# A change to a kernel

A Trainium2 kernel in Tile. Each change is traced through the code before it is run; then its result is given, and at the end why.

## The inputs

From the reference program:

~~~python
D_MODEL = 1024
BATCH = 1
SEQ = 1024
DEPTH = 1
GRID_W = 64
CTX_LEN = 256
N_DIR = 2
RET_HEADS = 4
RET_DK = 128
RET_DV = 128
RET_WIDTH = RET_HEADS * RET_DV
RET_CHUNK = 128
RWKV_HEADS = 8
RWKV_N = 64
RWKV_WIDTH = RWKV_HEADS * RWKV_N
DECAY_LORA = 32
AAA_LORA = 32
GATE_LORA = 96
D_FF = 2816
N_MOD = 9
ROPE_BASE = 10000.0
NORM_EPS = 1e-6
RET_GN_EPS = 1e-5
RWKV_GN_EPS = 64e-5
IN_SPLITS = (RET_WIDTH, 2 * RET_WIDTH, 3 * RET_WIDTH, 4 * RET_WIDTH,
             4 * RET_WIDTH + RWKV_WIDTH, 4 * RET_WIDTH + 2 * RWKV_WIDTH, 4 * RET_WIDTH + 3 * RWKV_WIDTH,
             4 * RET_WIDTH + 3 * RWKV_WIDTH + D_MODEL)
IN_WIDTH = 4 * RET_WIDTH + 3 * RWKV_WIDTH + 2 * D_MODEL
kernel_name = 'hybrid_retention_rwkv7_macaron_dit'
_first_inputs = setup_inputs
_narrow_inputs = setup_inputs
~~~

## The kernel

This version passes the check below. Parts that the changes do not touch are left out, as marked.

~~~python
import math
from contextlib import ExitStack
import numpy as np
import concourse.bass as bass
import concourse.tile as tile
from concourse import mybir
from concourse.masks import make_identity
from concourse._compat import with_exitstack
F32 = mybir.dt.float32
F32R = mybir.dt.float32r
AF = mybir.ActivationFunctionType
ALU = mybir.AluOpType
PSUM = bass.MemoryType.PSUM
P = 128
D = 1024
KT = 8
TL = 1024
# ... lines 18 to 23 left out
class Kern:
# ... lines 25 to 42 left out
    def unit(self, src, shape=1):
# ... lines 44 to 47 left out
        for i in range(self.parts):
# ... lines 49 to 53 left out
            s = slice(i * n, (i + 1) * n)
            nc.scalar.activation(hi[:, s], raw, AF.Copy)
# ... lines 56 to 59 left out
    def mm3(self, ps, w, ws, x, xs, start, stop, full=None):
        mm = self.nc.tensor.matmul
        xs = (full, xs) if full else xs
        mm(ps, w[0][:, ws], x[0][xs], start=start, stop=False)
        mm(ps, w[0][:, ws], x[1][xs], start=False, stop=False)
        mm(ps, w[1][:, ws], x[0][xs], start=False, stop=stop)
    def proj(self, ps, w, u, n):
        for k in range(KT):
            self.mm3(ps, w, slice(k * P, (k + 1) * P), u, (slice(None), k, slice(0, n)), k == 0, k == KT - 1)
    def bcast_rows(self, r, nb, pp, tag="nps"):
        rb = pp.tile([P, 512], F32, tag=tag, name="nrb")[:, :nb * P]
        for j in range(nb):
            self.nc.tensor.matmul(rb[:, j * P:(j + 1) * P], r[:, j:j + 1].to_broadcast([P, P]), self.ident, start=True, stop=True)
# ... lines 73 to 86 left out
        ps = pp.tile([P, 512], F32, tag=tag, name="nps")
# ... lines 88 to 93 left out
    def modulate(self, h, u, c0, n, rb, sc, sh, pool, nt=4):
        nc = self.nc
        for k in range(KT):
# ... lines 97 to 99 left out
            if k % 2:
                nc.scalar.activation(t, t, AF.Identity, bias=sh[:, k:k + 1])
                nc.scalar.activation(hi, t, AF.Copy)
                nc.gpsimd.tensor_tensor(out=lo, in0=t, in1=hi.bitcast(F32), op=ALU.subtract)
            else:
                nc.scalar.activation(hi, t, AF.Identity, bias=sh[:, k:k + 1])
                nc.vector.scalar_tensor_tensor(out=lo, in0=t, scalar=sh[:, k:k + 1], in1=hi.bitcast(F32), op0=ALU.add, op1=ALU.subtract)
    def columns(self, names, pool, pp, eng, tag):
# ... lines 108 to 111 left out
        for nm, n in names:
            ap = self.a[nm]
# ... lines 114 to 117 left out
        ps = pp.tile([P, 512], F32, tag="tp", name="vps")
        nc.tensor.transpose(ps[:, :rows], t[:rows, :], self.ident[:rows, :rows])
        v = self.keep.tile([P, rows], F32, tag=tag, name=tag)
        nc.vector.tensor_copy(out=v, in_=ps[:, :rows])
        r = 0
        for nm, n in names:
            self.vec[nm] = v[:, r:r + n]
            r += n
    def mod_first(self, pool, pm, pp, between):
        nc = self.nc
        ps = [pm.tile([P, 512], F32, tag="modr%d" % j, name="modr%d" % j) for j in range(4)]
# ... lines 129 to 136 left out
        for j in range(4):
# ... lines 138 to 140 left out
            else:
                nc.scalar.activation(to, ps[j][:2, :], AF.Copy)
        pt = pp.tile([P, 512], F32, tag="tp", name="modt")
        for m in range(16):
            nc.tensor.transpose(pt[:, 2 * m:2 * m + 2], rows[m // 8][:, m % 8 * P:m % 8 * P + P], self.ident[:2, :2])
        return self.mod_out(0, pt, 2), self.mod_out(1, pt[:, 16:], 2)
    def mod_out(self, ch, ps, nv):
        nc = self.nc
        out = []
        for v in range(nv):
            o = self.keep.tile([P, 8], F32, tag="mod%d_%d" % (ch, v), name="mod%d_%d" % (ch, v))
            nc.vector.tensor_tensor(out=o, in0=ps[:, v:v + 2 * 8:2], in1=self.vec["b_mod"][:, ch * 8:(ch + 1) * 8], op=ALU.add)
            out.append(o)
        return out
    def mod_dve(self, ch, nv, pool, pp, tag):
        nc = self.nc
        st = {}
        def piece(hf):
            if hf == 0:
                st["ps"] = pp.tile([P, 512], F32, tag=tag, name="modps")
            ps = st["ps"]
# ... lines 162 to 179 left out
    def scale_of(self, g, m, name):
        o = self.keep.tile([P, 8], F32, tag=name, name=name)
        self.nc.vector.scalar_tensor_tensor(out=o, in0=m, scalar=1.0, in1=g, op0=ALU.add, op1=ALU.mult)
        return o
    def ffn(self, ctx, u, h, groups, wg, wu, wd, gates, G, extra=(), done=None, cut=512, two=False, **where):
        nc, tc = self.nc, self.tc
        hp = ctx.enter_context(tc.tile_pool(name="hid", bufs=G + 1, **where))
# ... lines 187 to 191 left out
        def hidden(g_, u_, grp):
# ... lines 193 to 201 left out
            nc.scalar.activation(hh, s, AF.Copy)
# ... lines 203 to 205 left out
        def down(fs, grp, o=0, w=None):
            c0, n, v = grp
            w = w or n
            for m in range(KT):
                ps = pd.tile([P, 512], F32, tag="psd", name="psd")[:, :w]
                for i, (wd_, hid) in enumerate(fs):
                    self.mm3(ps, wd_, slice(m * P, (m + 1) * P), hid, slice(o, o + w), i == 0, i == len(fs) - 1, full=slice(None))
# ... lines 213 to 232 left out
        after = []
# ... lines 234 to 255 left out
    def start(self, ctx, h, u):
# ... lines 257 to 262 left out
        self.cs = self.keep.tile([P, KT, 2], F32, tag="cs", name="cs")
        nc.scalar.activation(self.cs[:, :, 0], self.vec["c"], AF.Silu)
        nc.scalar.activation(self.cs[:, :, 1], self.vec["c_ctx"], AF.Silu)
        ssq = {c0: sp.tile([P, 4], F32, tag="ssq%d" % c0, name="ssq", bufs=1)[:, :n // P] for c0, n, v in GROUPS}
        def tokens(c0, j):
# ... lines 268 to 273 left out
            for half in range(2):
                ps = pp.tile([P, 512], F32, tag="tp", name="xps")
                for k in range(4):
                    kk = half * 4 + k
                    nc.tensor.transpose(ps[:, k * P:(k + 1) * P], xt[:, kk * P:(kk + 1) * P], self.ident)
                to, of = h[:, half * 4:half * 4 + 4, tb * P:(tb + 1) * P], ps.rearrange("p (k t) -> p k t", k=4)
                if half:
                    nc.vector.tensor_copy(out=to, in_=of)
                else:
                    nc.scalar.activation(to, of, AF.Copy)
# ... lines 284 to 291 left out
        scs = [self.scale_of(self.vec["g_ffn1"], m1[v], "sc1_%d" % v) for v in range(2)]
# ... lines 293 to 297 left out
        self.columns([("rwkv_mu_rkv", 12), ("rwkv_mu_x", 24), ("rwkv_w0", 8), ("rwkv_a0", 8), ("rwkv_k_k", 4), ("rwkv_k_a", 4),
                   ("rwkv_r_k", 4), ("rwkv_ln_w", 4), ("rwkv_ln_b", 4)], sp, pp, nc.scalar, "vec1")
    def ffn1(self, ctx, h, u, done):
        nc, tc, a = self.nc, self.tc, self.a
        gates, now = [], []
        sx = ctx.enter_context(ExitStack())
        def pools(name, bufs):
            now[:] = [sx.enter_context(tc.tile_pool(name=name, bufs=bufs, side="right")), sx.enter_context(tc.tile_pool(name=name + "p", bufs=1, space=PSUM, side="right"))]
        def swap():
            sx.close()
            pools("n2", 1)
        pools("modp", 3)
        def gate1():
            for p in self.mod_dve(2, 2, *now, "mps"):
                p()
            for v in range(2):
                g = self.keep.tile([P, 8], F32, tag="g1_%d" % v, name="g1_%d" % v)
                nc.vector.tensor_scalar(out=g, in0=self.mods[2][v], scalar1=0.5, scalar2=None, op0=ALU.mult)
                gates.append(g)
        side = [gate1]
        for ch in range(3, 9):
            side += self.mod_dve(ch, 2 if ch < 5 else 1, *now, "mps")
        side.append(swap)
        self.ffn(ctx, u, h, GROUPS, a["ffn1_w_gate"][0], a["ffn1_w_up"][0], a["ffn1_w_down"][0], lambda: gates, 1, side, lambda c0, n: done(*now, c0, n), two=True)
LAT = ((0, 512), (512, 512))
ALL = ((0, 512), (512, 512), (1024, 256))
TURN = (ALL[0], ALL[2], ALL[1])
# ... lines 325 to 330 stand in the diff
        self.dram = {}
    def scratch(self, ctx):
        pool = ctx.enter_context(self.tc.tile_pool(name="dram", bufs=1, space=bass.MemoryType.DRAM))
        for nm, shape in (("h", [P, KT, TL]), ("r", [4, P, TL]), ("k", [4, P, T]), ("v", [4, P, T]), ("kk", [4, P, T]), ("wah", [P, T]), ("wal", [P, T]), ("na0", [4, P, T]), ("na1", [4, P, T]), ("td0", [4, P, T]), ("td1", [4, P, T]),
                          ("g", [4, P, TL]), ("q", [4, P, TL]), ("rk", [4, P, T]), ("rv", [4, P, T]), ("sg", [4, P, TL]),
                          ("gret", [KT, P, TL]), ("grw", [KT, P, TL])):
            self.dram[nm] = pool.tile(shape, F32, tag=nm, name="d_" + nm)
        for i in range(2):
            self.dram["u", i] = pool.tile([P, KT, T], F32, tag="u%d" % i, name="d_u%d" % i)
        for p in range(8):
            for nm, shape in (("bv", [4, P, P]), ("y", [P, 512]), ("rw", [4, P, P])):
                self.dram[nm, p] = pool.tile(shape, F32, tag=nm + str(p), name="d_" + nm + str(p))
    def split(self, hi, lo, src, eng=None):
        nc = self.nc
        nc.scalar.activation(hi, src, AF.Copy)
        (eng or nc.vector).tensor_tensor(out=lo, in0=src, in1=hi.bitcast(F32), op=ALU.subtract)
    def zero_pads(self, pad):
        nc = self.nc
        nc.gpsimd.memset(pad[:, 0:1], 0.0)
        nc.gpsimd.memset(pad[:, TL + 1:TL + 3], 0.0)
        nc.gpsimd.memset(pad[:, PADW - 1:PADW], 0.0)
    def lora(self, u, pool, pp, pk):
        nc, K, a = self.nc, self.K, self.a
        late = []
        mx = K.vec["rwkv_mu_x"]
        for part in range(2):
# ... lines 357 to 359 left out
            if part == 0:
                for z in range(2):
                    for i, nm in enumerate(("rwkv_w1", "rwkv_a1")):
                        c0 = i * 64 + z * 32
                        nc.sync.dma_start(out=raw[:, :, c0:c0 + 32], in_=a[nm][0, z].rearrange("(k p) c -> p k c", p=P))
# ... lines 365 to 375 left out
            for w, nm in ((wa, "a"), (wb, "b")):
# ... lines 377 to 380 left out
            def pr(ps, w, c0, n):
                for k in range(KT):
                    us = (slice(None), k, slice(0, n))
                    nc.tensor.matmul(ps, w[0][:, k], u[c0][0][us], start=k == 0, stop=False)
                    nc.tensor.matmul(ps, w[0][:, k], u[c0][1][us], start=False, stop=False)
                    nc.tensor.matmul(ps, w[1][:, k], u[c0][0][us], start=False, stop=k == KT - 1)
            if part == 0:
                w2 = self.lora_weights(pool)
            pad = pool.tile([P, PADW], F32, tag="pad", name="lpad")[:ncol]
            self.zero_pads(pad)
            for c0, n in groups:
                ps = pp.tile([P, 512], F32, tag="mm", name="lps")[:ncol, :n]
                pr(ps, sp[1], c0, n)
                nc.scalar.activation(pad[:, pcol(c0):pcol(c0) + n], ps, AF.Copy)
# ... lines 395 to 399 left out
            for c0, n in groups:
                ps = pp.tile([P, 512], F32, tag="mm", name="lps")[:ncol, :n]
# ... lines 402 to 404 left out
                nc.vector.tensor_tensor(out=t, in0=pad[:, q0 - 1:q0 - 1 + n], in1=pad[:, q0 + 1:q0 + 1 + n], op=ALU.add)
                nc.vector.tensor_tensor(out=t, in0=t, in1=ps, op=ALU.add)
                if part == 0:
                    nc.scalar.activation(t[:64], t[:64], AF.Tanh)
# ... lines 409 to 417 left out
                def out(c0=c0, n=n, th=th, tl=tl):
                    for hp in range(4):
                        ps = pk.tile([P, 512], F32, tag="kk", name="gps")
                        hs = slice(hp * P, (hp + 1) * P)
# ... lines 422 to 424 left out
                        nc.scalar.activation(o, ps, AF.Copy)
# ... lines 426 to 428 left out
    def lora_weights(self, pool):
        nc, v = self.nc, self.K.vec
        w2 = pool.tile([96, 4, 512], F32R, tag="l2w", name="l2w", bufs=1)
        for q in range(4):
            src = self.a["rwkv_w2" if q < 2 else "rwkv_a2"][0, q % 2]
            raw = pool.tile([P, 512], F32, tag="lt", name="l2r")[:96]
            for b in range(3):
                nc.sync.dma_start(out=raw[32 * b:32 * b + 32], in_=src)
            nc.scalar.activation(w2[:, q], raw, AF.Copy)
            nc.gpsimd.tensor_tensor(out=w2[64:, q], in0=raw[64:], in1=w2[64:, q].bitcast(F32), op=ALU.subtract)
        self.hw0 = pool.tile([P, 16], F32, tag="hw0", name="hw0", bufs=1)
        for j, nm in enumerate(("rwkv_w0", "rwkv_a0")):
            nc.vector.tensor_scalar(out=self.hw0[:, 8 * j:8 * j + 8], in0=v[nm], scalar1=0.5, scalar2=None, op0=ALU.mult)
        self.turns = ["lraw", "lwa", "lwb"]
        return w2
    def lora_out(self, c0, n, w2, pool, pk):
        nc = self.nc
        st = {}
        def piece(q):
            if q == 0:
                st["x"] = pool.tile([96, 4, 512], F32R, tag="l2x", name="l2x", bufs=1)[:, :, :n]
                for b, s in enumerate("hlh"):
                    src = self.dram["wa" + s].rearrange("(q p) t -> p q t", p=32)[:, :, c0:c0 + n]
                    nc.sync.dma_start(out=st["x"][32 * b:32 * b + 32].bitcast(F32), in_=src)
            dst = self.dram[("td", "na")[q // 2] + str(q % 2)]
            for h0 in (0, 2):
                self.turns = self.turns[1:] + self.turns[:1]
                o = pool.tile([P, KT, P], F32, tag=self.turns[0], name="l2o", bufs=1).rearrange("p k c -> p (k c)").rearrange("p (h t) -> p h t", h=2)[:, :, :n]
                for j in range(2):
# ... lines 458 to 464 stand in the diff
        return [lambda q=q: piece(q) for q in range(4)]
    def rkv(self, u, pool, pp, pk):
        nc, K, a = self.nc, self.K, self.a
        mu = K.vec["rwkv_mu_rkv"]
        om = K.keep.tile([P, 12], F32, tag="om", name="om")
        nc.vector.tensor_scalar(out=om, in0=mu, scalar1=-1.0, scalar2=1.0, op0=ALU.mult, op1=ALU.add)
        hm = K.keep.tile([P, 12], F32, tag="hm", name="hm")
        nc.vector.tensor_scalar(out=hm, in0=mu, scalar1=0.5, scalar2=None, op0=ALU.mult)
        late = []
        def heads(j, nm, hps):
            groups = LAT if j == 0 else ALL
            ws = [K.cols(a["w_in"][0], 2048 + 512 * j + hp * P) for hp in hps]
            pads = [pool.tile([P, PADW], F32, tag="pad", name="rpad") for hp in hps]
            for pad in pads:
                self.zero_pads(pad)
            for c0, n in groups:
                for w, pad in zip(ws, pads):
                    ps = pp.tile([P, 512], F32, tag="mm", name="rps")[:, :n]
                    K.proj(ps, w, u[c0], n)
                    nc.scalar.activation(pad[:, pcol(c0):pcol(c0) + n], ps, AF.Copy)
                    for x in late[:1 + (len(late) > 99)]:
                        late.remove(x)
                        x()
            for hp, pad in zip(hps, pads):
                s = pool.tile([P, T], F32, tag="rs", name="rs", bufs=3)
                c = j * 4 + hp
# ... lines 491 to 499 stand in the diff
        for hps in (0, 1), (2, 3):
            heads(1, "k", hps)
        late += self.lora(u, pool, pp, pk)
        for j, nm in ((2, "v"), (0, "r")):
            for hp in range(4):
                heads(j, nm, (hp,))
        for x in late:
            x()
    def unit_keys(self, hp, k, pool, pp):
        nc, K = self.nc, self.K
        kc = K.vec["rwkv_k_k"][:, hp:hp + 1]
        for c0, n in ALL:
            ks = k[:, c0:c0 + n]
            sq, x, y = (pool.tile([P, 512], F32, tag="kk%d" % i, name="kk%d" % i, bufs=1)[:, :n] for i in range(3))
            nc.scalar.activation(sq, ks, AF.Square, scale=kc)
            ps = pp.tile([P, 512], F32, tag="kk", name="kkps")[:, :n]
            nc.tensor.matmul(ps, self.cst["blk"], sq, start=True, stop=True)
            nc.vector.tensor_scalar(out=x, in0=ps, scalar1=1e-24, scalar2=None, op0=ALU.max)
            nc.scalar.activation(sq, x, AF.Sqrt)
            nc.vector.reciprocal(out=y, in_=sq)
            nc.vector.tensor_tensor(out=sq, in0=y, in1=y, op=ALU.mult)
            nc.vector.tensor_tensor(out=x, in0=sq, in1=x, op=ALU.mult)
            nc.vector.tensor_scalar(out=x, in0=x, scalar1=-0.5, scalar2=1.5, op0=ALU.mult, op1=ALU.add)
# ... lines 523 to 534 left out
        ps = pp.tile([P, 512], F32, tag="f", name="fps")[:, :n]
        self.K.proj(ps, self.K.cols(self.a["w_in"][0], col), u, n)
        return ps
    def qkvg(self, u, pool, pp):
        nc, a = self.nc, self.a
        for c0, n, u in self.groups(TURN, u, True):
            lat = c0 < TL
            if lat:
# ... lines 543 to 546 left out
            for hd in range(4):
                for i, nm in enumerate(("q", "rk", "rv", "sg")):
                    if i in (0, 3) and not lat:
# ... lines 550 to 552 left out
                    if i == 3:
                        nc.scalar.activation(t, ps, AF.Tanh, scale=0.5)
                        nc.vector.scalar_tensor_tensor(out=t, in0=t, scalar=1.0, in1=ps, op0=ALU.add, op1=ALU.mult)
                    else:
                        nc.scalar.activation(t, ps, AF.Copy)
                    if i < 2 and lat:
# ... lines 559 to 565 left out
                    nc.sync.dma_start(out=self.dram[nm][hd, :, c0:c0 + n], in_=t)
    def gates(self, u, pool, pp):
        for c0, n, u in self.groups(LAT[::-1], u, True):
            for m0, nm in ((3584, "gret"), (4608, "grw")):
                for m in range(8):
                    ps = self.block(u, n, m0 + m * P, pp)
                    g = pool.tile([P, 512], F32, tag="gs", name="gs")
                    self.nc.scalar.activation(g, ps, AF.Tanh, scale=0.5)
                    self.nc.sync.dma_start(out=self.dram[nm][m, :, c0:c0 + n], in_=g)
def host_consts():
# ... lines 576 to 593 left out
    for z in range(2):
        ta, tr = (t if z == 0 else 63 - t), t
        ja, jr = (j if z == 0 else 63 - j), j
        for e in range(2):
            A, R = slice(ab(e), ab(e) + 64), slice(64 - ab(e), 128 - ab(e))
            for rows, js in ((A, ja), (R, jr)):
                msk[rows, z, e, A] = (js < ta) if z == 0 else (js > ta)
                msk[rows, z, e, R] = (js <= tr) if z == 0 else (js > tr)
    return {"cos": cos, "sin": sin, "idx": idx, "dqe": np.ascontiguousarray(dqe), "dif": dif, "tri": tri, "blk": blk, "msk": msk}
C = 64
def ab(c):
    return 0 if c % 2 else 64
CE = math.exp(-0.5)
PAIRS = ([8, 9] + list(range(8)), [9, 8] + list(range(7, -1, -1)))
class Rwkv(Mixer):
    def consts_b(self, keep):
        nc, K, a, cst = self.nc, self.K, self.a, self.cst
        v = K.vec
        self.ka2 = keep.tile([P, 8], F32, tag="ka2", name="ka2")
        nc.vector.tensor_scalar(out=self.ka2[:, 0:4], in0=v["rwkv_k_a"], scalar1=-1.0, scalar2=None, op0=ALU.mult)
        nc.vector.tensor_scalar(out=self.ka2[:, 4:8], in0=v["rwkv_k_a"], scalar1=-1.0, scalar2=1.0, op0=ALU.mult, op1=ALU.add)
        self.cc = keep.tile([P, 2], F32, tag="cc", name="cc")
        nc.vector.memset(self.cc[:, 0:1], -0.5 * CE)
        nc.vector.memset(self.cc[:, 1:2], 0.5 * CE)
# ... lines 618 to 624 stand in the diff
        nc, K = self.nc, self.K
        TT = nc.vector.tensor_tensor
        p = PAIRS[z][s]
        lat, t0 = p < 8, p * P
        v4 = lambda x: x.rearrange("p h (c t) -> p h c t", t=C)
        d = {}
        for nm in ("r", "k", "v", "kk")[0 if lat else 1:]:
            d[nm] = tmp.tile([P, 4, P], F32, tag="in_" + nm, name="in_" + nm)
            nc.sync.dma_start(out=d[nm], in_=self.dram[nm][:, :, t0:t0 + P].rearrange("h p t -> p h t"))
        w = tmp.tile([P, 8, 65], F32, tag="w", name="w", bufs=2)
        wi = tmp.tile([P, 8, 65], F32, tag="wi", name="wi", bufs=2)
        ta = tmp.tile([P, 4, P], F32, tag="ta", name="ta", bufs=2)
        m = tmp.tile([P, 4, P], F32, tag="m", name="m", bufs=2)
        for x, nm in ((m, "td"), (ta, "na")):
            nc.sync.dma_start(out=x, in_=self.dram[nm + str(z)][:, :, t0:t0 + P].rearrange("h p t -> p h t"))
        pad, o = (0, 1) if z == 0 else (64, 0)
        th = m.rearrange("p h (c t) -> p (h c) t", t=C)
        one = self.one.rearrange("p c t -> p (c t)")
        rev = (lambda x: x) if z == 0 else (lambda x: x[:, ::-1])
        for x, sgn in ((w, 0), (wi, 1)):
            nc.gpsimd.memset(x[:, :, pad:pad + 1], 0.0)
            nc.scalar.activation(x[:, :, o:o + C], th, AF.Exp, scale=(0.5 if sgn else -0.5) * CE, bias=self.cc[:, sgn:sgn + 1])
            x = rev(x.rearrange("p c t -> p (c t)"))
            nc.vector.tensor_tensor_scan(x, x, one, 0.0, op0=ALU.mult, op1=ALU.add)
        pr, pi = (x.rearrange("p (h c) t -> p h c t", c=2) for x in (w, wi))
        inc, exc = (1, 0) if z == 0 else (0, 1)
        ar = ring.tile([P, 4, 4, C], F32, tag="ar", name="ar")
        bk = tmp.tile([P, 4, 4, C], F32, tag="bk", name="bk")
        pc = ring.tile([P, 8], F32, tag="pc", name="pc")
        nc.gpsimd.tensor_copy(out=pc, in_=w[:, :, 64 if z == 0 else 0])
        turn = (lambda x: x) if z == 0 else (lambda x: x[:, :, :, ::-1])
        TT(out=turn(ar[:, :, 1:3]), in0=v4(d["kk"]), in1=pr[:, :, :, exc:exc + C], op=ALU.mult)
        if lat:
            ri = inc if z == 0 else exc
            nc.gpsimd.tensor_tensor(out=ar[:, :, 0::3], in0=v4(d["r"]), in1=pr[:, :, :, ri:ri + C], op=ALU.mult)
        for hp in range(4):
            nc.scalar.activation(m[:, hp], ta[:, hp], AF.Identity, scale=self.ka2[:, hp:hp + 1], bias=self.ka2[:, 4 + hp:5 + hp])
        TT(out=m, in0=m, in1=d["k"], op=ALU.mult)
        TT(out=bk[:, :, 0::3], in0=v4(m), in1=pi[:, :, :, inc:inc + C], op=ALU.mult)
        TT(out=ta, in0=ta, in1=d["kk"], op=ALU.mult)
        TT(out=turn(bk[:, :, 1:3]), in0=v4(ta), in1=pi[:, :, :, inc:inc + C], op=ALU.mult)
        ar = ar.rearrange("p h f t -> p h (f t)").rearrange("p h (c x) -> p h c x", x=P)
        bk = bk.rearrange("p h f t -> p h (f t)").rearrange("p h (c x) -> p h c x", x=P)
        g = ring.tile([P, 2, 4, 2, P], F32, tag="g", name="g")
        for h0 in range(0, 4, 2):
            pss = [pp.tile([P, 2, 2, P], F32, tag="mm", name="gps") for h in range(2)]
            for j in range(2):
                for e in range(2):
                    xs = slice(0, P) if lat else slice(ab(e), ab(e) + C)
                    for h in range(2):
                        r = slice(64 * h, 64 * h + 64)
                        nc.tensor.matmul(pss[h][:, j, e, xs], bk[r, h0 + j, e], ar[r, h0 + j, e, xs], start=True, stop=True)
            for h in range(2):
                if lat:
                    TT(out=g[:, :, h0:h0 + 2, h].rearrange("p e j x -> p j e x"), in0=pss[h], in1=self.cst["msk"][:, z].unsqueeze(1).to_broadcast([P, 2, 2, P]), op=ALU.mult)
                else:
                    for e in range(2):
                        xs = slice(ab(e), ab(e) + C)
                        TT(out=g[:, e, h0:h0 + 2, h, xs], in0=pss[h][:, :, e, xs], in1=self.cst["msk"][:, z, e:e + 1, xs].to_broadcast([P, 2, C]), op=ALU.mult)
        if z == 0 and lat:
            x = d["r"]
            for hp in range(4):
                nc.vector.scalar_tensor_tensor(out=x[:, hp], in0=m[:, hp], scalar=K.vec["rwkv_r_k"][:, hp:hp + 1], in1=x[:, hp], op0=ALU.mult, op1=ALU.mult)
# ... lines 688 to 694 stand in the diff
        for h0 in range(0, 4, 2):
            ps = pp.tile([P, 2, 2, P], F32, tag="mm", name="btps")
            for j in range(2):
                for e in range(2):
                    nc.tensor.transpose(ps[:, j, e], bk[:, h0 + j, e], K.ident)
            nc.scalar.activation(bt[:, h0:h0 + 2], ps, AF.Copy)
        wv = ring.tile([P, 4, 2, P], F32, tag="wv", name="wv")
        ps = pp.tile([P, 4, P], F32, tag="mm", name="vtps")
        for hp in range(4):
            nc.tensor.transpose(ps[:, hp], d["v"][:, hp], K.ident)
        for e in range(2):
            r = slice(64 * e, 64 * e + 64)
            nc.scalar.activation(wv[r, :, e], ps[r], AF.Copy)
        return {"p": p, "ar": ar, "g": g, "bt": bt, "wv": wv, "pc": pc}
    def inverse(self, g, eng, tmp):
        nc = self.nc
        d0, d1 = (self.scr.tile([2, 2, 8, 32, 32], F32, tag="scr%d" % i, name="scr%d" % i) for i in range(2))
        n = tmp.tile([P, 32, 32], F32, tag="invn", name="invn", bufs=2)
        x = tmp.tile([P, 8, 32], F32, tag="invx", name="invx", bufs=2)
        t = tmp.tile([P, 72], F32, tag="invt", name="invt", bufs=2)
        ef = [(e, f, slice(ab(e) + 32 * f, ab(e) + 32 * f + 32)) for e in range(2) for f in range(2)]
        blk = lambda e, r: g[r, e, :, :, r].rearrange("i a b t -> i (a b) t")
        for e, f, r in ef:
            nc.sync.dma_start(out=d0[f, e].rearrange("q i t -> i q t"), in_=blk(e, r))
        nc.sync.dma_start(out=n, in_=d0.rearrange("f e q i t -> (f e q) (i t)").unsqueeze(0).to_broadcast([4, 32, 1024]))
        for j in range(4):
            nc.scalar.activation(x[32 * j:32 * j + 32], n[32 * j:32 * j + 32, j::4], AF.Copy)
        for i in range(1, 31):
            w, m = 31 - i, (i + 3) // 4
            tv = t[:, :m * w].rearrange("q (r c) -> q r c", c=w)
            eng.tensor_tensor(out=tv, in0=x[:, :m, i:i + 1].to_broadcast([P, m, w]), in1=n[:, i:i + 1, i + 1:].to_broadcast([P, m, w]), op=ALU.mult)
            eng.tensor_tensor(out=x[:, :m, i + 1:], in0=x[:, :m, i + 1:], in1=tv, op=ALU.add)
        for j in range(4):
            r = slice(32 * j, 32 * j + 32)
            eng.memset(x[r].rearrange("q k t -> q (k t)")[:, j::36], 1.0)
            nc.sync.dma_start(out=d1[:, :, :, j::4].rearrange("f e q k t -> (f e q) k t"), in_=x[r])
        for e, f, r in ef:
            nc.sync.dma_start(out=blk(e, r), in_=d1[f, e].rearrange("q i t -> i q t"))
# ... lines 733 to 789 stand in the diff
        t0 = p * P
        b3 = [P, 8, 64]
        y3 = y.rearrange("p (h v) -> p h v", v=64)
        mu = tmp.tile([P, 8], F32, tag="ymu", name="ymu")
        nc.vector.tensor_reduce(out=mu, in_=y3, axis=mybir.AxisListType.X, op=ALU.add)
        nc.vector.tensor_scalar(out=mu, in0=mu, scalar1=1.0 / 64, scalar2=None, op0=ALU.mult)
        nc.vector.tensor_tensor(out=y3, in0=y3, in1=mu.unsqueeze(2).to_broadcast(b3), op=ALU.subtract)
        sq = tmp.tile(b3, F32, tag="ysq", name="ysq", bufs=2)
        nc.scalar.activation(sq, y3, AF.Square)
        var = tmp.tile([P, 8], F32, tag="yvar", name="yvar")
        nc.vector.tensor_reduce(out=var, in_=sq, axis=mybir.AxisListType.X, op=ALU.add)
        nc.vector.tensor_scalar(out=var, in0=var, scalar1=1.0 / 64, scalar2=64e-5, op0=ALU.mult, op1=ALU.add)
        rs = K.rsqrt(tmp, var, 8, "yr")
        nc.vector.tensor_tensor(out=y3, in0=y3, in1=rs.unsqueeze(2).to_broadcast(b3), op=ALU.mult)
        ps = pp.tile([P, 4, P], F32, tag="us", name="ytps")
        for hp in range(4):
# ... lines 806 to 812 stand in the diff
            nc.gpsimd.tensor_tensor(out=o, in0=o, in1=x, op=op)
        nc.scalar.dma_start(out=self.dram["rw", p].rearrange("h p t -> p h t"), in_=o)
    def recurrences(self, ctx):
        nc, tc = self.nc, self.tc
        pool = lambda nm, bufs, **k: ctx.enter_context(tc.tile_pool(name=nm, bufs=bufs, **k))
        tmp, ring, ct = pool("btmp", 1), pool("bring", 4), pool("bct", 2)
        self.scr = pool("bscr", 2, space=bass.MemoryType.DRAM)
        pp, pc = pool("bpp", 2, space=PSUM, side="right"), pool("bpc", 2, space=PSUM)
        items = [(s, z) for s in range(10) for z in range(2)]
        un, seen = {}, set()
        def ready(i):
            s, z = items[i]
            un[i] = self.prep(s, z, ring, tmp, pp)
            self.inverse(un[i]["g"], nc.vector, tmp)
        for i in range(3):
            ready(i)
        late, joined = [], set()
        def join(i):
            if i in un and i not in joined:
                joined.add(i)
                self.join(un[i]["g"], tmp, pc)
        for s in range(10):
            old, ys, late, runs = late, [], [], []
            for z in range(2):
# ... lines 837 to 843 left out
                runs.append(self.chain(u, z, y, p not in seen, s == 9, ct, pc))
                join(2 * s + z)
                next(runs[z])
            for p, y in old:
                self.readout(p, y, ct, pc)
# ... lines 849 to 862 left out
        for p, y in late:
            self.readout(p, y, ct, pc)
    def fill(self, u, pf):
        rpool = lambda ctx, nm, bufs: ctx.enter_context(self.tc.tile_pool(name=nm, bufs=bufs, side="right"))
# ... lines 867 to 870 left out
    def retentions(self, ctx, ro, pp):
        rt, rl = (ctx.enter_context(self.tc.tile_pool(name=nm, bufs=1, side="right")) for nm in ("rtmp", "rload"))
# ... lines 873 to 880 left out
    def gammas(self, keep):
        nc, a = self.nc, self.a
        x = keep.tile([P, 8], F32, tag="gx", name="gx")
        nc.scalar.dma_start(out=x, in_=a["ret_decay_logit"][0].rearrange("z h -> (z h)").unsqueeze(0).to_broadcast([P, 8]))
        t = [keep.tile([P, 8], F32, tag="gt%d" % i, name="gt%d" % i) for i in range(5)]
# ... lines 886 to 896 left out
        lg = keep.tile([P, 8], F32, tag="lg", name="lg")
        nc.vector.scalar_tensor_tensor(out=lg, in0=x, scalar=0.0, in1=t[2], op0=ALU.min, op1=ALU.subtract)
        self.dchunk = keep.tile([P, 8], F32, tag="dchunk", name="dchunk")
        nc.scalar.activation(self.dchunk, lg, AF.Exp, scale=128.0)
        ks = 128 ** -0.5
        idx = keep.tile(list(a["cst_idx"].shape), F32, tag="c_idx", name="c_idx")
        nc.scalar.dma_start(out=idx, in_=a["cst_idx"])
        self.dk = keep.tile([P, 8], F32, tag="dk", name="dk")
        for z in range(2):
            nc.scalar.activation(self.dk[:, 4 * z:4 * z + 4], lg[:, 4 * z:4 * z + 4], AF.Exp, scale=idx[:, z:z + 1])
        nc.vector.tensor_scalar(out=self.dk, in0=self.dk, scalar1=ks, scalar2=None, op0=ALU.mult)
        self.lg = lg
    def masks(self, hd, keep, cst):
        nc, lg = self.nc, self.lg
        dq = []
        for z in range(2):
            d = keep.tile([P, P], F32, tag="dq%d" % z, name="dq%d" % z)
            nc.scalar.activation(d, cst["dqe"][:, z], AF.Exp, scale=lg[:, 4 * z + hd:4 * z + hd + 1])
            dq.append(d)
        ms = [keep.tile([P, P], F32, tag="gm%d" % z, name="gm%d" % z) for z in range(2)]
        for z in range(2):
            nc.scalar.activation(ms[z], cst["dif"][:, z], AF.Exp, scale=lg[:, 4 * z + hd:4 * z + hd + 1])
# ... lines 919 to 921 left out
    def retention(self, hd, ro, cst, pool, load, pp):
        nc, K = self.nc, self.K
        four = lambda nm: pp.tile([P, 4, P], F32, tag="f", name=nm)
# ... lines 925 to 928 left out
        for x, nm in ((k, "rk"), (q, "q")):
            nc.sync.dma_start(out=x, in_=self.dram[nm][hd])
        blocks = [(b0, min(4, 10 - b0)) for b0 in range(0, 10, 4)]
        vh = load.tile([P, 10, P], F32, tag="rv", name="rv", bufs=2)
        for b0, nb in blocks:
            ps = four("vps")
            for j in range(nb):
                nc.tensor.transpose(ps[:, j], vt[:, b0 + j], K.ident)
            nc.scalar.activation(vh[:, b0:b0 + nb], ps[:, :nb], AF.Copy)
        kt = [load.tile([P, 10, P], F32, tag="rkt", name="rkt", bufs=2) for z in range(2)]
        for b0, nb in blocks:
            ps = four("ktps")
            for j in range(nb):
                nc.tensor.transpose(ps[:, j], k[:, (b0 + j) * P:(b0 + j + 1) * P], K.ident)
            for z in range(2):
                nc.scalar.activation(kt[z][:, b0:b0 + nb], ps[:, :nb], AF.Copy, scale=self.dk[:, 4 * z + hd:4 * z + hd + 1])
        yield
        st = [pool.tile([P, 8, P], F32, tag="rst%d" % z, name="rst%d" % z) for z in range(2)]
        for z, seq in enumerate(([8, 9] + list(range(7)), [9, 8] + list(range(7, 0, -1)))):
            cur = None
            for s0 in range(0, 9, 4):
                ps = four("stps")
                for j, c in enumerate(seq[s0:s0 + 4]):
                    nc.tensor.matmul(ps[:, j], kt[z][:, c], vh[:, c], start=True, stop=True)
                for j in range(min(4, 9 - s0)):
# ... lines 954 to 957 left out
                    else:
                        dst = st[z][:, (s - 1) if z == 0 else (8 - s)]
# ... lines 960 to 964 left out
        for c0 in (0, 4):
            ps = four("scps")
# ... lines 967 to 969 left out
            nc.vector.tensor_tensor(out=pm[c0], in0=ps, in1=gm.unsqueeze(1).to_broadcast([P, 4, P]), op=ALU.mult)
# ... lines 971 to 973 left out
        for c0 in (0, 4):
            qd = [pool.tile([P, 4, P], F32, tag="rqd%d" % z, name="rqd", bufs=1) for z in range(2)]
            for z, eng in ((0, nc.vector), (1, nc.gpsimd)):
                eng.tensor_tensor(out=qd[z], in0=q4(c0), in1=dq[z].unsqueeze(1).to_broadcast([P, 4, P]), op=ALU.mult)
            py = four("yps")
            for j in range(4):
                for z in range(2):
                    nc.tensor.matmul(py[:, j], qd[z][:, j], st[z][:, c0 + j], start=z == 0, stop=False)
                nc.tensor.matmul(py[:, j], pm[c0][:, j], vh[:, c0 + j], start=False, stop=True)
            nc.scalar.activation(yt[:, c0:c0 + 4], py, AF.Copy)
# ... lines 984 to 992 left out
        rs = K.rsqrt(pool, ve, 8, "rr")
        nc.vector.tensor_scalar(out=rs, in0=rs, scalar1=0.5, scalar2=None, op0=ALU.mult)
        for c0 in (0, 4):
            ps = four("ytps")
            for j in range(4):
                c = c0 + j
                nc.vector.tensor_scalar(out=yt[:, c], in0=yt[:, c], scalar1=mv[:, c, 0:1], scalar2=rs[:, c:c + 1], op0=ALU.subtract, op1=ALU.mult)
                nc.tensor.transpose(ps[:, j], yt[:, c], K.ident)
            cs = slice(c0 * P, (c0 + 4) * P)
            nc.vector.tensor_tensor(out=sg[:, cs], in0=sg[:, cs], in1=ps.rearrange("p c t -> p (c t)"), op=ALU.mult)
            self.split(ro[0][:, hd, cs], ro[1][:, hd, cs], sg[:, cs])
class Rest(Rwkv):
    def heads(self, big, nm):
        return big.tile([P, 4, TL], F32R, tag="h", name=nm + "h"), big.tile([P, 4, TL], F32R, tag="l", name=nm + "l")
# ... lines 1007 to 1013 left out
    def heads_out(self, x, wo, gate, pool, pp, out):
        nc, K = self.nc, self.K
        for m in range(KT):
            if m % 2 == 0:
                w = K.unit(self.a[wo][0][:, m * P:(m + 2) * P].rearrange("(k p) c -> p k c", p=P), 4)
            for c0, n in LAT:
                gt = pool.tile([P, 512], F32, tag="gt", name=gate)
                nc.sync.dma_start(out=gt, in_=self.dram[gate][m, :, c0:c0 + n])
                ps = pp.tile([P, 512], F32, tag="mm", name="rwps")
                for k in range(4):
                    o = k * 256 + m % 2 * P
                    K.mm3(ps, w, slice(o, o + P), x, (slice(None), k, slice(c0, c0 + n)), k == 0, k == 3)
# ... lines 1026 to 1032 left out
    def merge_ret(self, x, h, u, pool, pp):
        nc = self.nc
        def out(m, c0, n, gt, ps):
# ... lines 1036 to 1038 left out
            nc.scalar.activation(hi, gt, AF.Copy, scale=0.5)
            nc.vector.scalar_tensor_tensor(out=lo, in0=gt, scalar=0.5, in1=hi.bitcast(F32), op0=ALU.mult, op1=ALU.subtract)
        self.heads_out(x, "w_ret_o", "gret", pool, pp, out)
    def residual(self, u, h, pp, done):
        nc, K = self.nc, self.K
        for ms in ((0, 1), (2, 3, 4), (5, 6, 7)):
            ws = [(m, K.cols(self.a["w_out"][0], m * P)) for m in ms]
            for c0, n in LAT:
                for m, w in ws:
                    hs = h[:, m, c0:c0 + n]
                    nc.sync.dma_start(out=hs, in_=self.dram["h"][:, m, c0:c0 + n])
                    ps = pp.tile([P, 512], F32, tag="mm", name="ops")
# ... lines 1051 to 1054 left out
    def final(self, h, out, c0, n, pool, pn, pp, gf):
        nc, K = self.nc, self.K
        nb = n // P
        r = K.inv_rms(K.sum_squares(h, c0, n, pool, pn), nb, pool)
        for b in range(nb):
            o = pool.tile([P, 2, 512], F32, tag="o", name="o", bufs=2)
            t0 = c0 + b * P
            for half in range(2):
                ps = pp.tile([P, 512], F32, tag="gu", name="fps")
                for j in range(4):
                    nc.tensor.transpose(ps[:, j * P:(j + 1) * P], h[:, half * 4 + j, t0:t0 + P], K.ident)
# ... lines 1066 to 1068 left out
def tile_kernel(ctx, tc, a, out):
    nc = tc.nc
    K = Kern(tc, a)
    K.mods, K.vec = {}, {}
# ... lines 1073 to 1076 left out
    K.keep = ctx.enter_context(tc.tile_pool(name="keep", bufs=1))
    K.keep.tile([P, 56], F32, tag="even", name="even")
    K.ident = K.keep.tile([P, P], F32, tag="ident", name="ident")
    make_identity(nc, K.ident)
    K.ones = K.keep.tile([P, 2], F32, tag="ones", name="ones")
# ... lines 1082 to 1087 left out
    right = lambda ctx, nm: ctx.enter_context(tc.tile_pool(name=nm, bufs=1, side="right"))
    left = lambda ctx, nm, bufs=1: ctx.enter_context(tc.tile_pool(name=nm, bufs=bufs))
    banks = lambda ctx, nm, bufs, **k: ctx.enter_context(tc.tile_pool(name=nm, bufs=bufs, space=PSUM, **k))
# ... lines 1091 to 1101 left out
    def mixer_in(pool, pp, c0, n):
# ... lines 1103 to 1106 left out
        if c0 != 512:
            K.sc2 = K.scale_of(K.vec["g_mix"], K.mods[4][v], "sc2_%d" % v)
# ... lines 1109 to 1133 left out
    s1, s2, sw, rs = ExitStack(), ExitStack(), ExitStack(), ExitStack()
# ... lines 1135 to 1138 left out
    pool = right(rs, "u")
    u = {c0: hl(pool, c0, n, str(c0)) for c0, n in LAT}
    h = right(rs, "h").tile([P, KT, TL], F32, tag="h", name="h")
    K.wpools(sw, 2, 3, side="right")
# ... lines 1143 to 1149 left out
    w2, (K.wraw, K.wspl) = (K.wraw, K.wspl), w1
    n3, n3p = left(s3, "n3"), banks(s3, "n3p", 2, side="right")
    sc = K.scale_of(K.vec["g_ffn2"], K.mods[7][0], "sc3")
    g2 = K.keep.tile([P, 8], F32, tag="g2", name="g2")
    nc.vector.tensor_scalar(out=g2, in0=K.mods[8][0], scalar1=0.5, scalar2=None, op0=ALU.mult)
    M.residual(u, h, pp, lambda c0, n: K.modulate(h, u[c0], c0, n, K.norm_rows(h, c0, n, n3, n3p), sc, K.mods[6][0], n3, 3))
    K.wraw, K.wspl = w2
# ... lines 1157 to 1159 left out
    with ExitStack() as s:
        fp, pn = left(s, "ftmp"), banks(s, "fpp", 1)
        gf = fp.tile([P, D], F32, tag="gf", name="gf")
        nc.scalar.dma_start(out=gf, in_=a["g_final"].unsqueeze(0).to_broadcast([P, D]))
# ... lines 1164 to 1166 left out
    rs.close()
_INS = ["x", "c", "ctx", "c_ctx", "w_mod", "b_mod", "g_ffn1", "ffn1_w_gate", "ffn1_w_up", "ffn1_w_down", "g_mix", "w_in",
        "ret_decay_logit", "w_ret_o", "rwkv_mu_rkv", "rwkv_mu_x", "rwkv_w0", "rwkv_w1", "rwkv_w2", "rwkv_a0", "rwkv_a1",
        "rwkv_a2", "rwkv_g1", "rwkv_g2", "rwkv_k_k", "rwkv_k_a", "rwkv_r_k", "rwkv_ln_w", "rwkv_ln_b", "w_rwkv_o", "w_out",
# ... lines 1171 to 1191 left out
~~~

## The check

Each version is built for the chip and then run in the instruction-level simulator with its race detector on. The run must end, and the outputs must be finite and agree with the reference within bounds. A version can fail by a data race, a semaphore race, a deadlock, NaN or inf, wrong values, a read of memory that it has not written, or a refusal by the build. The simulator fills memory that was never written with NaN and refuses most reads of bytes that still belong to an earlier tile. Tile gives a tile its slot at its first write; tiles of one tag take their slots in the order in which the code first writes them, while other ready work may be reordered; a deadlock over slots is found when the kernel is built.

## Change 1, to the kernel above

~~~diff
--- before.py
+++ after.py
@@ -325,6 +325,9 @@
 PADW = 1284
 def pcol(c0):
     return c0 + 1 if c0 < TL else c0 + 3
+def turned(x, hp):
+    x = x.rearrange("p (b c t) -> p b c t", c=2, t=64)
+    return x[:, :, ::-1] if hp % 2 else x
 class Mixer:
     def __init__(self, K, cst):
         self.K, self.nc, self.tc, self.a, self.cst = K, K.nc, K.tc, K.a, cst
@@ -458,7 +461,7 @@
                     hp = h0 + j
                     ps = pk.tile([P, 512], F32, tag="l2", name="l2ps", bufs=2)[:, :n]
                     nc.tensor.matmul(ps, w2[:, q, hp * P:(hp + 1) * P], st["x"][:, q], start=True, stop=True)
-                    nc.scalar.activation(o[:, j], ps, AF.Tanh, scale=0.5, bias=self.hw0[:, 4 * q + hp:4 * q + hp + 1])
+                    nc.scalar.activation(turned(o[:, j], hp), turned(ps, 0), AF.Tanh, scale=0.5, bias=self.hw0[:, 4 * q + hp:4 * q + hp + 1])
                 if q > 1:
                     nc.vector.tensor_scalar(out=o, in0=o, scalar1=-0.5, scalar2=-0.5, op0=ALU.mult, op1=ALU.add)
                 nc.sync.dma_start(out=dst[h0:h0 + 2, :, c0:c0 + n].rearrange("h p t -> p h t"), in_=o)
@@ -491,9 +494,12 @@
                 for t0, n in ((0, TL), (TL, TC))[:1 if j == 0 else 2]:
                     o = pcol(t0)
                     sv, pv = s[:, t0:t0 + n], pad[:, o:o + n]
-                    nc.vector.tensor_tensor(out=sv, in0=pad[:, o - 1:o - 1 + n], in1=pad[:, o + 1:o + 1 + n], op=ALU.add)
+                    s4 = turned(sv, 0)
+                    nc.vector.tensor_tensor(out=s4, in0=turned(pad[:, o - 1:o - 1 + n], hp), in1=turned(pad[:, o + 1:o + 1 + n], hp), op=ALU.add)
                     nc.scalar.activation(pv, pv, AF.Copy, scale=om[:, c:c + 1])
-                    nc.vector.scalar_tensor_tensor(out=sv, in0=sv, scalar=hm[:, c:c + 1], in1=pv, op0=ALU.mult, op1=ALU.add)
+                    p4 = turned(pv, hp)
+                    for x, y in [(sv, pv)] if hp % 2 == 0 else [(s4[:, :, i], p4[:, :, i]) for i in range(2)]:
+                        nc.vector.scalar_tensor_tensor(out=x, in0=x, scalar=hm[:, c:c + 1], in1=y, op0=ALU.mult, op1=ALU.add)
                     nc.sync.dma_start(out=self.dram[nm][hp, :, t0:t0 + n], in_=sv)
                 if j == 1:
                     late.insert(0, lambda hp=hp, s=s: self.unit_keys(hp, s, pool, pk))
@@ -618,7 +624,7 @@
         self.one = keep.tile([P, 8, 65], F32, tag="one", name="one")
         nc.vector.memset(self.one, 0.0)
         nc.vector.memset(self.one[:, :, 0:1], 1.0)
-        self.S = [keep.tile([P, 4, P], F32, tag="S%d" % z, name="S%d" % z) for z in range(2)]
+        self.S = [keep.tile([P, 4, 64], F32, tag="S%d" % z, name="S%d" % z) for z in range(2)]
         for z in range(2):
             nc.vector.memset(self.S[z], 0.0)
     def prep(self, s, z, ring, tmp, pp):
@@ -688,7 +694,8 @@
             ps = pp.tile([P, 4, P], F32, tag="mm", name="bops")
             for hp in range(4):
                 nc.tensor.matmul(ps[:, hp], self.cst["blk"], x[:, hp], start=True, stop=True)
-            TT(out=x, in0=d["v"], in1=ps, op=ALU.mult)
+            for hp in range(4):
+                TT(out=turned(x[:, hp], hp), in0=turned(d["v"][:, hp], 0), in1=turned(ps[:, hp], 0), op=ALU.mult)
             nc.sync.dma_start(out=self.dram["bv", p].rearrange("h p t -> p h t"), in_=x)
         nc.gpsimd.tensor_tensor(out=bk.rearrange("p h c x -> p (h c) x"), in0=bk.rearrange("p h c x -> p (h c) x"), in1=pc.unsqueeze(2).to_broadcast([P, 8, P]), op=ALU.mult)
         bt = ring.tile([P, 4, 2, P], F32, tag="bt", name="bt")
@@ -733,57 +740,72 @@
     def join(self, g, tmp, pq):
         nc, K = self.nc, self.K
         tt = tmp.tile([P, 8, 32], F32, tag="tt", name="tt")
-        for e in range(2):
-            of, os = ab(e), ab(e) + 32
-            rf, rs = slice(of, of + 32), slice(os, os + 32)
-            gb = lambda r, q, c: g[r, e, q // 2, q % 2, c]
-            pst, psh, psx = (pq.tile([P, 8, 32], F32, tag="us", name=nm) for nm in ("tps", "hps", "xps"))
-            for q in range(8):
-                nc.tensor.matmul(pst[rf, q], gb(rf, q, rf), K.ident[rf, rf], start=True, stop=True, tile_position=(of, of))
+        ers = [(e, ab(e), ab(e) + 32, slice(ab(e), ab(e) + 32), slice(ab(e) + 32, ab(e) + 64)) for e in range(2)]
+        gb = lambda e, r, q, c: g[r, e, q // 2, q % 2, c]
+        pst = pq.tile([P, 8, 32], F32, tag="us", name="tps")
+        for q in range(8):
+            for e, of, os, rf, rs in ers:
+                nc.tensor.matmul(pst[rf, q], gb(e, rf, q, rf), K.ident[rf, rf], start=True, stop=True, tile_position=(of, of))
+        for e, of, os, rf, rs in ers:
             nc.scalar.activation(tt[rf], pst[rf], AF.Copy)
-            for q in range(8):
-                nc.tensor.matmul(psh[rs, q], gb(rf, q, rs), tt[rf, q], start=True, stop=True, tile_position=(of, os))
+        psh = pq.tile([P, 8, 32], F32, tag="us", name="hps")
+        for q in range(8):
+            for e, of, os, rf, rs in ers:
+                nc.tensor.matmul(psh[rs, q], gb(e, rf, q, rs), tt[rf, q], start=True, stop=True, tile_position=(of, os))
+        for e, of, os, rf, rs in ers:
             nc.scalar.activation(tt[rs], psh[rs], AF.Copy)
-            for q in range(8):
-                nc.tensor.matmul(psx[rf, q], tt[rs, q], gb(rs, q, rs), start=True, stop=True, tile_position=(os, of))
+        psx = pq.tile([P, 8, 32], F32, tag="us", name="xps")
+        for q in range(8):
+            for e, of, os, rf, rs in ers:
+                nc.tensor.matmul(psx[rf, q], tt[rs, q], gb(e, rs, q, rs), start=True, stop=True, tile_position=(os, of))
+        for e, of, os, rf, rs in ers:
             nc.vector.tensor_copy(out=g[rf, e, :, :, rs].rearrange("p a b t -> p (a b) t"), in_=psx[rf])
     def chain(self, un, z, y, first, last, tmp, ps_):
         nc = self.nc
         p, ar, g, bt, wv, pc = (un[k] for k in ("p", "ar", "g", "bt", "wv", "pc"))
         mm = nc.tensor.matmul
         hc = [slice(64 * h, 64 * h + 64) for h in range(2)]
-        every = [(hp, h) for hp in range(4) for h in range(2)]
+        every, other = [(hp, h) for hp in range(4) for h in range(2)], [(hp, h) for h in range(2) for hp in range(4)]
         lat, S = p < 8, self.S[z]
-        f4 = lambda x: x.rearrange("p h v -> p (h v)")
+        four = lambda x: x.rearrange("p (a b) v -> p a b v", b=2)
         for e in (0, 1) if z == 0 else (1, 0):
-            A, R = slice(ab(e), ab(e) + 64), slice(64 - ab(e), 128 - ab(e))
+            c = [e ^ (hp & 1) for hp in range(4)]
+            A, R = [slice(ab(x), ab(x) + 64) for x in c], [slice(64 - ab(x), 128 - ab(x)) for x in c]
             q = ps_.tile([P, 4, P], F32, tag="q", name="q")
-            qr, ac = (slice(0, P), slice(0, P)) if lat else (A, A)
-            for hp in range(4):
-                mm(q[qr, hp], ar[:, hp, e, ac], S[:, hp], start=hp == 0, stop=False)
             for hp, h in every:
-                mm(q[A, hp, hc[h]], g[R, e, hp, h, A], wv[R, hp, e, hc[h]], start=False, stop=(hp, h) == (3, 1))
+                qr = slice(0, P) if lat else A[hp]
+                mm(q[qr, hp, hc[h]], ar[hc[h], hp, c[hp], qr], S[hc[h], hp], start=h == 0 and hp < (1 if lat else 2), stop=False)
+            for hp, h in other:
+                mm(q[A[hp], hp, hc[h]], g[R[hp], c[hp], hp, h, A[hp]], wv[R[hp], hp, c[hp], hc[h]], start=False, stop=hp > 1 and h == 1)
             qa = tmp.tile([P, 4, P], F32, tag="qa", name="qa")
-            nc.scalar.activation(qa[A], q[A], AF.Copy)
+            if lat:
+                nc.scalar.activation(qa, q, AF.Copy)
+            else:
+                for i in range(2):
+                    nc.scalar.activation(qa[A[i], i::2], q[A[i], i::2], AF.Copy)
             us = ps_.tile([P, 4, P], F32, tag="us", name="u")
-            for hp, h in every:
-                mm(us[A, hp, hc[h]], g[A, e, hp, h, A], qa[A, hp, hc[h]], start=True, stop=True)
-            nc.scalar.activation(wv[A, :, e], us[A], AF.Copy)
+            for hp, h in other:
+                mm(us[A[hp], hp, hc[h]], g[A[hp], c[hp], hp, h, A[hp]], qa[A[hp], hp, hc[h]], start=True, stop=True)
+            for i in range(2):
+                nc.scalar.activation(wv[A[i], i::2, c[i]], us[A[i], i::2], AF.Copy)
             if not (last and e == 1 - z):
                 st = us.rearrange("p h v -> p (h v)")[:, :256].rearrange("p (h v) -> p h v", h=4)
                 for hp, h in every:
-                    mm(st[hc[h], hp], bt[:, hp, e, hc[h]], wv[:, hp, e, hc[h]], start=True, stop=True)
-                for h in range(2):
-                    nc.gpsimd.tensor_tensor(out=S[hc[h], :, hc[h]], in0=S[hc[h], :, hc[h]], in1=pc[hc[h], e::2].unsqueeze(2).to_broadcast([64, 4, 64]), op=ALU.mult)
-                for h in range(2):
-                    nc.vector.tensor_tensor(out=S[hc[h], :, hc[h]], in0=S[hc[h], :, hc[h]], in1=st[hc[h]], op=ALU.add)
+                    mm(st[hc[h], hp], bt[:, hp, c[hp], hc[h]], wv[:, hp, c[hp], hc[h]], start=True, stop=True)
+                p4 = pc.rearrange("p (a x) -> p a x", x=4)
+                p4 = (p4[:, :, 0::3] if e == 0 else p4[:, :, 1:3]).unsqueeze(3).to_broadcast([P, 2, 2, 64])
+                nc.gpsimd.tensor_tensor(out=four(S), in0=four(S), in1=p4, op=ALU.mult)
+                nc.vector.tensor_tensor(out=S, in0=S, in1=st, op=ALU.add)
             if lat:
-                for hp, h in every:
-                    mm(q[R, hp, hc[h]], g[:, e, hp, h, R], wv[:, hp, e, hc[h]], start=False, stop=(hp, h) == (3, 1))
-                if first:
-                    nc.scalar.activation(y[R], f4(q[R]), AF.Copy)
-                else:
-                    nc.vector.tensor_tensor(out=y[R], in0=y[R], in1=f4(q[R]), op=ALU.add)
+                for hp, h in other:
+                    mm(q[R[hp], hp, hc[h]], g[:, c[hp], hp, h, R[hp]], wv[:, hp, c[hp], hc[h]], start=False, stop=hp > 1 and h == 1)
+                y4 = y.rearrange("p (h v) -> p h v", h=4)
+                for i in range(2):
+                    yo, qo = y4[R[i], i::2], q[R[i], i::2]
+                    if first:
+                        nc.scalar.activation(yo, qo, AF.Copy)
+                    else:
+                        nc.vector.tensor_tensor(out=yo, in0=yo, in1=qo, op=ALU.add)
             yield
     def readout(self, p, y, tmp, pp):
         nc, K = self.nc, self.K
@@ -806,7 +828,7 @@
             nc.tensor.transpose(ps[:, hp], y[:, hp * P:(hp + 1) * P], K.ident)
         o = sq.rearrange("p a b -> p (a b)").rearrange("p (a b) -> p a b", a=4)
         for hp in range(4):
-            nc.vector.tensor_scalar(out=o[:, hp], in0=ps[:, hp], scalar1=K.vec["rwkv_ln_w"][:, hp:hp + 1], scalar2=K.vec["rwkv_ln_b"][:, hp:hp + 1], op0=ALU.mult, op1=ALU.add)
+            nc.vector.tensor_scalar(out=turned(o[:, hp], 0), in0=turned(ps[:, hp], hp), scalar1=K.vec["rwkv_ln_w"][:, hp:hp + 1], scalar2=K.vec["rwkv_ln_b"][:, hp:hp + 1], op0=ALU.mult, op1=ALU.add)
         x = y.rearrange("p (h t) -> p h t", h=4)
         for src, op in ((self.dram["bv", p], ALU.add), (self.dram["g"][:, :, t0:t0 + P], ALU.mult)):
             nc.scalar.dma_start(out=x, in_=src.rearrange("h p t -> p h t"))
~~~

### Trace

1. The hunks in order.
- New `turned(x, hp)`: views the free axis as `b c t` (c=2, t=64), reversed along c for odd `hp`.
- `lora_out`: the Tanh writes `turned(o[:, j], hp)` from PSUM tag `l2`.
- `heads`: `sv` is built from turned `pad` views; odd `hp` uses two `scalar_tensor_tensor` ops.
- `S` shrinks from `[P, 4, P]` to `[P, 4, 64]`.
- `prep`: four `TT` ops write `turned(x[:, hp], hp)` for DRAM `bv`.
- `join`: both `e` share `pst`, `psh`, `psx` (tag `us`, pool `pc`, 2 bufs).
- `chain`: per-pair chunk `c`, slices `A`, `R`, new matmuls into `q` and `us`, new `S` update, wider `qa` copy.
- `readout`: reads `turned(ps[:, hp], hp)`.

2. Are the producers consistent? For n = 1024, 256, 512, b is 8, 2, 4, all whole. For odd `hp`, `s4[b,c,t]` receives `pad` left and right neighbours at position `(b, 1-c, t)`, and `p4[:, :, i]` is the centre at `(b, 1-i)`. So r, k, v, and `kk` through `unit_keys`, are stored with chunks swapped. `td` and `na` are swapped by the Tanh write with `hp = h0 + j`. The negative step sits on a later dimension, and dim 0 stays the partition. All six inputs of `prep` share one slot order per head pair.

3. Does `bv` come back in token order? `ps` and `d["v"]` are in slot order, and the write goes to `turned(x, hp)`, which undoes the swap. The in-place risk: `x` is `d["r"]`, read by the `blk` matmuls before the `TT`, and the inputs are `d["v"]` and `ps`, so no overlap. One PSUM input only.

4. Chunk index in `chain`. Time step e, odd `hp`: the data sits in slot `e ^ 1`, which is `c[hp]`. With `ab(0)=64`, `ab(1)=0`: at e=0, even `hp` has A=64:128, R=0:64, and odd `hp` has A=0:64, R=64:128. At e=1 they swap. Even `hp` writes `y` rows R = e·64, token order. Odd `hp` writes time e to rows `64-ab(e^1)`: e=0 gives 64:128, swapped. `readout` undoes this with `turned(ps[:, hp], hp)`. The two steps together cover every row and column of `y`.

5. Decay `p4`. `pc` index is `hp*2 + slot`; with `x=4`, a is the pair and x = (hp%2)·2 + slot. e=0 needs (even, 0)=0 and (odd, 1)=3, which is `0::3`. e=1 needs 1 and 2, which is `1:3`. The shape `[P, 2, 2, 64]` matches `four(S)`. `st` is `[P, 4, 64]`, written on both `hc[h]` halves for all four `hp`, so the full-width add reads written bytes.

6. Written-bits of `q`, latent case. `q` is 4·128 fp32 = 2 KiB, one bank. `start` holds for `h == 0 and hp < 1`: the first matmul covers partitions 0:128 and clears the bank on four quadrants. The seven others hit disjoint columns with clear bits and overwrite. The second `q` loop accumulates. Context case at e=0: `hp=0` starts on 64:128, `hp=1, h=0` starts on 0:64. Before that only `hp=0` has written, on the other quadrants, so no partial sum loses its bits.

7. `qa` reads. Latent: all of `q` was written by the first loop. Context: `q[A[i], i::2]` matches `A[hp]` for `hp` of parity i. `wv[A[i], i::2, c[i]]` is filled from `us[A[i], i::2]`, and the R half of slot e was written in `prep` at rows `64*e`, equal to `64-ab(e)`. The `st` matmul then reads a complete `wv[:, hp, c[hp]]`.

8. Row tiles in the first `q` loop. The line is `mm(q[qr, hp, hc[h]], ar[hc[h], hp, c[hp], qr], S[hc[h], hp], ...)` over `every`. Trips:
- (0,0): rows 0:64, output columns 0:64.
- (0,1): rows 64:128, columns 64:128.
- (1,0): rows 0:64, columns 128:192.
- (3,1), the last: rows 64:128, columns 448:512.

Both `h` values use the same `qr`, so consecutive matmuls from different row tiles write the same bank and the same quadrants. The old loop contracted over all 128 rows with a block-diagonal `S`, a single row tile; the change removes that. Does anything order the pair? The Trainium skill, "PSUM — Partial Sum Buffer", states that different row tiles may not access one bank at the same time, that software must synchronise them, and that such writes of one tiling mode into one bank × quadrant raise a collision. The Trainium skill, "TensorE: Matmul & The Clock Gate", states that matmuls on distinct row groups run concurrently, starting a few nanoseconds apart, although they start and end in program order. Tile gives two TensorE instructions queue order only. The two matmuls share no data dependency through another engine, and no wait is printed between them. In `prep` the same `r = slice(64*h, ...)` pattern goes to separate tiles `pss[h]`; the new loop has one tile. This conflict occurs on the first `chain` call (s=0, z=0, p=8, context: `qr` = 64:128 for both trips).

9. The `other` loops. In the `us` loop, trip (0,0) uses rows 64:128 into partitions 64:128, trip (1,0) rows 0:64 into partitions 0:64: different row tiles, one bank, disjoint quadrants. The second `q` loop follows the same scheme.

10. `join`. Trips alternate e=0 (`of`=64) and e=1 (`of`=0). `pst` gets row tiles 64 and 0 into quadrants 2 and 0; `psh` into quadrants 3 and 1; `psx` row tiles 96 and 32 into quadrants 2 and 0. One bank, different quadrants each time. The measured collision is per bank × quadrant, while the quoted vendor rule is per bank. If the check applies it per bank, the conflict arises here, earlier, since `join(2 * s + z)` precedes `next(runs[z])`; the class is the same. Slots: `psx` waits for `pst`, released by the `tt[rf]` copies, which read only `pst`. Whether other `us` tiles are live across lines 849 to 862 is left out; within `chain`, `us` is fully consumed before the `yield`.

11. Weighing. The index algebra and first reads close in steps 2 to 7, and no slot cycle shows in the printed lines. The fault found is step 8: adjacent TensorE writes from row tiles 0 and 64 into one bank and quadrant of `q`, with nothing but queue order between them, present on every schedule. Step 10 is a possible earlier instance of the same kind. The forecast is a PSUM bank conflict reported as a data race.

Verdict before the run: it fails with a data race (chance of passing: 17 in 100).

### Result

The version failed with a data race.

~~~text
PsumBankConflict: PSUM bank conflict (core 0): PE WRITE(q_10673) and the earlier PE WRITE(q_10673) both use PSUM bank 2, partitions 64-95, and nothing orders them: the earlier instruction is PE instruction #6129 and engine PE is only synchronized with PE instructions through #6085. PSUM collision: two Tensor Engine matmuls from different row tiles (stationary operands at SBUF partitions 0 and 64, tiling mode 64x64) write the same PSUM bank quadrant (partitions 64-127 and 64-127) without ordering. The PE array runs different row tiles of one tiling mode concurrently; on trn2 this is NRT error 1004 (PSUM_COLLISION) at 4 or more fp32 columns per matmul and silently wrong sums at 1-2 columns.
Prior Instruction I-10674 :  PE Matmult wait:S[DVE_49]>=1142 out=[dt.float32@q_10673_set+32768:[[512, 64], [1, 64]]] in=[dt.float32@S0_10090_set:[[256, 64], [1, 64]], dt.float32@ar_10129_set+64:[[1024, 64], [1, 64]]] start_tensor_calc=True stop_tensor_calc=False tile_size=(64, 64) tile_position=(0, 64) 
Current Instruction I-10675 :  PE Matmult out=[dt.float32@q_10673_set+32832:[[512, 64], [1, 64]]] in=[dt.float32@S0_10090_set+16384:[[256, 64], [1, 64]], dt.float32@ar_10129_set+65600:[[1024, 64], [1, 64]]] start_tensor_calc=False stop_tensor_calc=False tile_size=(64, 64) tile_position=(64, 64) 
~~~

## Why change 1 failed

Another version passed the same check. Against the failing version:

~~~diff
--- before.py
+++ after.py
@@ -624,7 +624,7 @@
         self.one = keep.tile([P, 8, 65], F32, tag="one", name="one")
         nc.vector.memset(self.one, 0.0)
         nc.vector.memset(self.one[:, :, 0:1], 1.0)
-        self.S = [keep.tile([P, 4, 64], F32, tag="S%d" % z, name="S%d" % z) for z in range(2)]
+        self.S = [keep.tile([P, 4, P], F32, tag="S%d" % z, name="S%d" % z) for z in range(2)]
         for z in range(2):
             nc.vector.memset(self.S[z], 0.0)
     def prep(self, s, z, ring, tmp, pp):
@@ -772,20 +772,19 @@
             c = [e ^ (hp & 1) for hp in range(4)]
             A, R = [slice(ab(x), ab(x) + 64) for x in c], [slice(64 - ab(x), 128 - ab(x)) for x in c]
             q = ps_.tile([P, 4, P], F32, tag="q", name="q")
-            for hp, h in every:
-                qr = slice(0, P) if lat else A[hp]
-                mm(q[qr, hp, hc[h]], ar[hc[h], hp, c[hp], qr], S[hc[h], hp], start=h == 0 and hp < (1 if lat else 2), stop=False)
+            for hp in range(4):
+                mm(q[A[hp], hp], ar[:, hp, c[hp], A[hp]], S[:, hp], start=hp < 2, stop=False)
             for hp, h in other:
                 mm(q[A[hp], hp, hc[h]], g[R[hp], c[hp], hp, h, A[hp]], wv[R[hp], hp, c[hp], hc[h]], start=False, stop=hp > 1 and h == 1)
             qa = tmp.tile([P, 4, P], F32, tag="qa", name="qa")
-            if lat:
-                nc.scalar.activation(qa, q, AF.Copy)
-            else:
-                for i in range(2):
-                    nc.scalar.activation(qa[A[i], i::2], q[A[i], i::2], AF.Copy)
+            for i in range(2):
+                nc.scalar.activation(qa[A[i], i::2], q[A[i], i::2], AF.Copy)
             us = ps_.tile([P, 4, P], F32, tag="us", name="u")
             for hp, h in other:
                 mm(us[A[hp], hp, hc[h]], g[A[hp], c[hp], hp, h, A[hp]], qa[A[hp], hp, hc[h]], start=True, stop=True)
+            if lat:
+                for hp in range(4):
+                    mm(q[R[hp], hp], ar[:, hp, c[hp], R[hp]], S[:, hp], start=hp < 2, stop=False)
             for i in range(2):
                 nc.scalar.activation(wv[A[i], i::2, c[i]], us[A[i], i::2], AF.Copy)
             if not (last and e == 1 - z):
@@ -794,8 +793,10 @@
                     mm(st[hc[h], hp], bt[:, hp, c[hp], hc[h]], wv[:, hp, c[hp], hc[h]], start=True, stop=True)
                 p4 = pc.rearrange("p (a x) -> p a x", x=4)
                 p4 = (p4[:, :, 0::3] if e == 0 else p4[:, :, 1:3]).unsqueeze(3).to_broadcast([P, 2, 2, 64])
-                nc.gpsimd.tensor_tensor(out=four(S), in0=four(S), in1=p4, op=ALU.mult)
-                nc.vector.tensor_tensor(out=S, in0=S, in1=st, op=ALU.add)
+                for r in hc:
+                    nc.gpsimd.tensor_tensor(out=four(S[r, :, r]), in0=four(S[r, :, r]), in1=p4[r], op=ALU.mult)
+                for r in hc:
+                    nc.vector.tensor_tensor(out=S[r, :, r], in0=S[r, :, r], in1=st[r], op=ALU.add)
             if lat:
                 for hp, h in other:
                     mm(q[R[hp], hp, hc[h]], g[:, c[hp], hp, h, R[hp]], wv[:, hp, c[hp], hc[h]], start=False, stop=hp > 1 and h == 1)
~~~

The rule is stated by the message and by the Trainium skill, "PSUM — Partial Sum Buffer": matmuls from different row tiles of one tiling mode must not write one bank and quadrant unless something orders them, and program order on PE is not enough.

With `S` shrunk to `[P, 4, 64]`, the first loop of `chain` became `mm(q[qr, hp, hc[h]], ar[hc[h], hp, c[hp], qr], S[hc[h], hp], ...)` over `every`. Consecutive trips read rows 0:64, then 64:128, with the same `qr`. I-10674 has `tile_position=(0, 64)` and I-10675 has `(64, 64)`. Their offsets 32768 = 64·512 and 32832 = 64·512 + 64 give partition 64, columns 0 and 64, of the single bank of `q`. The 64x64 tile and `S0` match `hp=0`, z=0 in the context case, where `qr` is `A[0]` = 64:128. I-10675 carries no wait.

In the earlier kernel, `mm(q[qr, hp], ar[:, hp, e, ac], S[:, hp], ...)` contracted over all 128 rows of a block-diagonal `S`, one tile.

The passing version restores `[P, 4, P]`, uses `ar[:, hp, c[hp], A[hp]], S[:, hp]` again, and updates only the diagonal blocks `S[r, :, r]`. That removes the pair, so it is a cure. A chip would be harmed: at 64 fp32 columns per matmul the skill page gives error 1004.

The trace in hindsight. The forecast was right. Step 8 decided it, naming the pair, partitions 64:128 and a context call of `chain` with z=0, as the message shows; the message does not print `s`. 

Step 10's doubt is settled for the checker: `join` is unchanged in the passing version, so alternating row tiles into different quadrants of one bank are accepted; on a chip, not run. Its slot remark rested on left-out lines, and the build found no deadlock.

To carry over. When a change splits a 128-row contraction into matmuls on 64-row halves, check whether neighbouring matmuls from different row tiles write the same PSUM bank and quadrant. Disjoint columns and program order on PE do not separate them.
